# A change to a kernel

A Trainium2 kernel in raw Bass for eight cores. Each change is traced through the code before it is run; then its result is given, and at the end why.

## The inputs

From the reference program:

~~~python
D_MODEL = 1024
BATCH = 1
SEQ = 1024
DEPTH = 2
CHUNK = 64
HEAD_DIM = 64
A_HEADS = 8
A_LEFT_CHUNKS = 8
A_MAX_REL = 256
B_Q_HEADS = 8
B_KV_HEADS = 2
B_GROUP = B_Q_HEADS // B_KV_HEADS
B_WINDOW = 128
B_LEFT_CHUNKS = B_WINDOW // CHUNK - 1
ROPE_THETA = 10000.0
RMS_EPS = 1e-6
WIDTH_A = A_HEADS * HEAD_DIM
WIDTH_B = B_Q_HEADS * HEAD_DIM
KV_WIDTH_B = B_KV_HEADS * HEAD_DIM
SPLITS = (WIDTH_A, WIDTH_A, WIDTH_A, WIDTH_A, WIDTH_B, KV_WIDTH_B, KV_WIDTH_B, WIDTH_B, D_MODEL, D_MODEL)
D_IN = sum(SPLITS)
kernel_name = "hybrid_chunked_relbias_swa_sink_gated_merge"
_drawn_inputs = setup_inputs
def setup_inputs(seed: int = 0) -> dict:
    key = jax.random.key(seed)
    ks = jax.random.split(key, 10)
    x = jax.random.normal(ks[0], (BATCH, SEQ, D_MODEL), jnp.float32)
    offsets = jax.random.randint(ks[1], (BATCH,), 0, 100000, dtype=jnp.int32)
    positions = offsets[:, None] + jnp.arange(SEQ, dtype=jnp.int32)[None, :]
    norm_g = 1.0 + 0.05 * jax.random.normal(ks[2], (DEPTH, D_MODEL), jnp.float32)
    w_in = jax.random.normal(ks[3], (DEPTH, D_MODEL, D_IN), jnp.float32) * D_MODEL ** -0.5
    rel_bias = 0.5 * jax.random.normal(ks[4], (DEPTH, A_HEADS, 2 * A_MAX_REL + 1), jnp.float32)
    sinks = 0.5 * jax.random.normal(ks[5], (DEPTH, B_Q_HEADS), jnp.float32)
    w_a_out = jax.random.normal(ks[6], (DEPTH, WIDTH_A, D_MODEL), jnp.float32) * WIDTH_A ** -0.5
    w_b_out = jax.random.normal(ks[7], (DEPTH, WIDTH_B, D_MODEL), jnp.float32) * WIDTH_B ** -0.5
    w_out = jax.random.normal(ks[8], (DEPTH, D_MODEL, D_MODEL), jnp.float32) * D_MODEL ** -0.5
    final_g = 1.0 + 0.05 * jax.random.normal(ks[9], (D_MODEL,), jnp.float32)
    return {"x": x, "positions": positions, "norm_g": norm_g, "w_in": w_in,
            "rel_bias": rel_bias, "sinks": sinks, "w_a_out": w_a_out,
            "w_b_out": w_b_out, "w_out": w_out, "final_g": final_g}
def setup_inputs(seed=0):
    import zlib
    import numpy as np
    out = dict(_drawn_inputs(seed))
    spreads = {}
    factors = {'norm_g': 6.359, 'sinks': 8.0}
    for name, (base, spread) in spreads.items():
        noise = np.random.default_rng([zlib.crc32(name.encode()), seed]).standard_normal(out[name].shape)
        drawn = base * np.exp(spread * noise) if base else spread * noise
        out[name] = __import__('jax').numpy.asarray(drawn.astype(out[name].dtype))
    for name, factor in factors.items():
        out[name] = (out[name] * factor).astype(out[name].dtype)
    return out
~~~

## The kernel

This version passes the check below. Parts that the changes do not touch are left out, as marked.

~~~python
from collections import namedtuple
from contextlib import ExitStack
import concourse.bass as bass
import numpy as np
from concourse import mybir
F32 = mybir.dt.float32
F32R = mybir.dt.float32r
I32 = mybir.dt.int32
ACT = mybir.ActivationFunctionType
ALU = mybir.AluOpType
CORES = 8
P = 128
DEPTH = 2
SEQ = 1024
D = 1024
CHUNK = 64
HD = 64
HEADS = 8
LEFT = {"A": 4, "B": 1}
A_MAX_REL = 256
WIDTH = HEADS * HD
KV_HEADS = 2
KVW = KV_HEADS * HD
HALF = HD // 2
ROPE_THETA = 10000.0
EPS = 1e-6
SCALE = HD ** -0.5
BIG = 1e30
PAD = -2.0 ** 93
KC = D // P
ST = SEQ // P
HP = HEADS // 2
COL = dict(zip(("qA", "kA", "vA", "zA", "qB", "kB", "vB", "zB", "gA", "gB"),
               np.cumsum([0, WIDTH, WIDTH, WIDTH, WIDTH, WIDTH, KVW, KVW, WIDTH, D]).tolist()))
QT = ([3, 4, 5, 6, 7], [7])
KT = ([0, 1, 2, 3, 4, 5, 6, 7], [3, 4, 5, 6, 7])
KBT = ([2, 3, 4, 5, 6, 7], [6, 7])
NQ = [len(q) * P for q in QT]
NA = 3
NB = 5 * P
HT = ([3, 4, 5, 6, 7, 0, 1, 2], [3, 4, 5, 6, 7])
HT0 = (0, len(HT[0]))
ROOTS = [(0, [3], 1), (0, [4], 2), (0, [5], 3), (0, [6, 7], 5), (0, [0, 1, 2], 8),
         (1, [3, 4, 5], 26), (1, [6, 7], 28), (2, [7], 32)]
ROOT1 = 5
SW = (LEFT["A"] + 1) * P
TW = 2 * A_MAX_REL + 1
EXT = SW + P - 1
TAB_STEPS = 17
MASK_STEPS = 13
PI2 = (6.25, 135 / 2 ** 12, 237 / 2 ** 20)
PI2 += (2 * np.pi - sum(PI2),)
Unit = namedtuple("Unit", "g i l which p u m keys")
def plan_units():
    units = []
    for l in range(DEPTH):
        i = 0
        for which in "AB":
            for p in range(HP):
                for u in (range(2) if which == "A" else [None]):
                    for m in QT[l]:
                        keys = list(range(max(0, m - LEFT[which]), m + 1))
                        units.append(Unit(len(units), i, l, which, p, u, m, keys))
                        i += 1
    return units
UNITS = plan_units()
OF_LAYER = [[t for t in UNITS if t.l == l] for l in range(DEPTH)]
END = [OF_LAYER[l][-1].g + 1 for l in range(DEPTH)]
FIRST_B = [[t for t in OF_LAYER[l] if t.which == "B"][0].i for l in range(DEPTH)]
def parts_of(t):
    if t.which == "B":
        return [(0, 2)]
    return [(0, len(t.keys))] if len(t.keys) <= 4 else [(0, 3), (3, len(t.keys) - 3)]
GROUP0 = np.cumsum([0] + [len(parts_of(t)) for t in UNITS]).tolist()
BLOCKS = [[("vA", 0), ("vA", 1), ("kA", 0), ("qA", 0), ("kA", 1), ("qA", 1), ("kA", 2), ("qA", 2), ("vA", 2), ("vA", 3),
           ("kA", 3), ("qA", 3), ("kB", 0), ("vB", 0)] + [("qB", i) for i in range(4)] + [("zA", i) for i in range(4)] +
          [("zB", i) for i in range(4)] + [(k, i) for i in range(KC) for k in ("gA", "gB", "ab")] +
          [("out", i) for i in range(KC)],
          [("vA", i) for i in range(4)] + [("qA", i) for i in range(4)] + [("kA", 0), ("kA", 1)] + [("kB", 0), ("vB", 0)] +
          [("qB", 0), ("qB", 1), ("kA", 2), ("kA", 3), ("qB", 2), ("qB", 3)] + [("zA", i) for i in range(4)] +
          [("zB", i) for i in range(4)] + [("gA", i) for i in range(KC)] + [("gB", i) for i in range(KC)] +
          [("ab", i) for i in range(KC)] + [("out", i) for i in range(KC)]]
NW = len(BLOCKS[0])
W = {(l, *b): l * NW + i for l in range(DEPTH) for i, b in enumerate(BLOCKS[l])}
def block_id(n):
    kind, i = BLOCKS[n // NW][n % NW]
    return {"ab": 42, "out": 42 + KC}[kind] + i if kind in ("ab", "out") else COL[kind] // P + i
SLOTS = 8
OUT1 = W[1, "out", 0]
def slot(n):
    if n < 18:
        return n % 4
    if n < NW:
        return (2, 3, 4, 5, 0, 1)[(n - 18) % 6]
    if n < OUT1:
        return (n - NW) % SLOTS
    return SLOTS + n - OUT1 if n < OUT1 + 4 else n - OUT1 - 2
FORMER, held = {}, {}
for n in range(2 * NW):
    FORMER[n] = held.get(slot(n))
    held[slot(n)] = n
Piece = namedtuple("Piece", "n l kind a b blocks tiles")
PIECES, PN = [], {}
def add_piece(l, kind, a, b, blocks, tiles):
    PN[l, kind, a, b] = len(PIECES)
    PIECES.append(Piece(len(PIECES), l, kind, a, b, [W[(l, *x)] for x in blocks], tiles))
    return len(PIECES) - 1
def v_pieces(l, half, tiles):
    return [add_piece(l, "V", half, t, [("vA", 2 * half), ("vA", 2 * half + 1)], [t]) for t in tiles]
def k_pieces(l, p, parts=None):
    return [add_piece(l, "K", p, i, [("kA", p)], [None]) for i in parts or range(3 if l == 0 else 2)]
def q_pieces(p):
    return [add_piece(0, "Q", p, i, [("qA", p)], [None]) for i in range(2)]
def kv_pieces(l):
    return [add_piece(l, "KV", 0, a, [("kB", 0), ("vB", 0)], [a, a + 1]) for a in KBT[l][::2]]
def qb_pieces(l, half):
    tiles = ([3, 4], [5, 6], [7]) if l == 0 else ([7],)
    return [add_piece(l, "QB", half, i, [("qB", 2 * half), ("qB", 2 * half + 1)], ts) for i, ts in enumerate(tiles)]
def z_pieces(l):
    if l == 0:
        return [add_piece(0, "Z", b, i, [("zA", b) if b < 4 else ("zB", b - 4)], [None]) for b in range(8) for i in range(2)]
    return [add_piece(1, "Z2", f, 0, [("zA", 2 * f), ("zA", 2 * f + 1)] if f < 2 else
                      [("zB", 2 * f - 4), ("zB", 2 * f - 3)], [7]) for f in range(4)]
FILL = [{}, {}]
def spread(l, pieces, first, last, ahead=0):
    chunks = [(n, c) for n in pieces for c in range(KC * len(PIECES[n].tiles))]
    steps, rest = last - first + 1, len(chunks) - ahead
    for s in range(-1 if ahead else 0, steps):
        some = chunks[:ahead] if s < 0 else chunks[ahead + rest * s // steps:ahead + rest * (s + 1) // steps]
        for n in sorted({n for n, _ in some}):
            of = [c for m, c in some if m == n]
            FILL[l].setdefault(first + s, []).append((n, of[0], of[-1] + 1))
V_FIRST = [v_pieces(0, 0, HT[0]), None]
spread(0, k_pieces(0, 0), -2, -2)
spread(0, q_pieces(0), -1, -1)
spread(0, k_pieces(0, 1) + q_pieces(1), 0, 8, KC - 1)
spread(0, k_pieces(0, 2) + q_pieces(2), 10, 18)
spread(0, v_pieces(0, 1, [0, 1, 2, 3]), 20, 22)
spread(0, v_pieces(0, 1, [4, 5]) + k_pieces(0, 3, [0]) + v_pieces(0, 1, [6]) + k_pieces(0, 3, [1]) + v_pieces(0, 1, [7]) +
       k_pieces(0, 3, [2]) + q_pieces(3), 23, 28)
spread(0, kv_pieces(0) + qb_pieces(0, 0), 30, 37)
spread(0, qb_pieces(0, 1), 40, 44)
spread(0, z_pieces(0), 45, 61)
V_FIRST[1] = [n for t in HT[1] for half in range(2) for n in v_pieces(1, half, [t])]
QA = [add_piece(1, "QA", half, 0, [("qA", 2 * half), ("qA", 2 * half + 1)], [7]) for half in range(2)]
spread(1, QA, -2, -2)
spread(1, k_pieces(1, 0), -1, -1)
spread(1, k_pieces(1, 1), 0, 0)
spread(1, kv_pieces(1), 1, 1)
spread(1, qb_pieces(1, 0), 2, 2)
spread(1, k_pieces(1, 2), 2, 2)
spread(1, k_pieces(1, 3), 3, 3)
spread(1, qb_pieces(1, 1), 4, 4)
Z2 = z_pieces(1)
G2 = [add_piece(1, "G2", br, c, [("gAgB"[2 * br:2 * br + 2], 2 * c), ("gAgB"[2 * br:2 * br + 2], 2 * c + 1)], [7])
      for br in range(2) for c in range(4)]
for i, n in enumerate(Z2 + G2):
    spread(1, [n], 5 + i, 5 + i)
STAGED = ("KV", "QB", "QA", "Z2")
STEP0 = (-2, -2)
LAG_T, LAG_V, LAG_Y = 2, 3, 4
STEPS = [len(OF_LAYER[0]) + LAG_Y, len(OF_LAYER[1]) + LAG_Y + 2]
ENDS = {}
for l in range(DEPTH):
    for s, some in FILL[l].items():
        for n, _, c in some:
            if c == KC * len(PIECES[n].tiles):
                ENDS[n] = s
OUT_AT, latest = {}, [-99, -99]
for x in PIECES:
    if x.n in ENDS:
        latest[x.l] = OUT_AT[x.n] = max(latest[x.l], ENDS[x.n] + (x.kind in STAGED))
def rank(kinds):
    no, out = 0, {}
    for x in PIECES:
        if x.kind in kinds:
            no += 1
            out[x.n] = no
    return out
OUT_NO = rank(("V", "K", "Q", "KV", "QB", "QA", "Z"))
STAGE_NO, ROPE_NO = rank(STAGED), rank(("KV", "QB"))
KV_NO, G2_NO, Z2_NO = rank(("KV",)), rank(("G2",)), rank(("Z2",))
def staged_at(l, s):
    return [x.n for x in PIECES if x.l == l and x.kind in STAGED and ENDS.get(x.n) == s]
def out_at(l, s):
    return [x.n for x in PIECES if x.l == l and OUT_AT.get(x.n) == s]
def lo_at(l, s):
    return [x.n for x in PIECES if x.l == l and x.n in OUT_NO and x.n in OUT_AT and
            OUT_AT[x.n] + (l == 0 and OUT_AT[x.n] >= 0) == s]
FIRST_USE, LAST_PIECE = {}, {}
for x in PIECES:
    for n in x.blocks:
        LAST_PIECE[n] = x.n
for l in range(DEPTH):
    for s in sorted(FILL[l], reverse=True):
        for n, c, _ in FILL[l][s]:
            if c == 0:
                for w in PIECES[n].blocks:
                    FIRST_USE[w] = s
SPLIT_AT = [{}, {}]
for n, s in ((6, 2), (7, 4), (8, 8), (9, 12), (10, 19), (11, 24), (12, 26), (13, 27), (14, 30), (15, 32), (16, 37), (17, 38),
             (18, 41), (19, 42), (20, 46), (21, 47), (22, 49), (23, 50), (24, 52), (25, 53), (26, 56), (27, 58), (28, 60)):
    SPLIT_AT[0].setdefault(s, []).append(n)
LATE0 = 29
LATE1 = W[1, "ab", 0]
BEFORE1 = W[1, "kA", 1]
for n in range(BEFORE1, LATE1):
    SPLIT_AT[1].setdefault(max(FIRST_USE[n] - 2, -2), []).append(n)
EARLY = 6
def release_step(n):
    return ENDS.get(LAST_PIECE.get(FORMER[n]), -9)
LOAD_AT = [{}, {}]
for n in range(EARLY, LATE0):
    s = max(release_step(n), 42 if n in (20, 21) else -9)
    LOAD_AT[0].setdefault(max(s, -1), []).append(n)
LOADS1 = W[1, "qA", 2]
for n in range(LOADS1, OUT1):
    LOAD_AT[1].setdefault(max(release_step(n), -1), []).append(n)
LOAD_AT[1][12] += range(OUT1, OUT1 + 4)
BIAS_BUFS = 3
BRANCH_ORDER = ((0, 0), (1, 0), (0, 1), (1, 1), (2, 0), (2, 1), (3, 0), (3, 1))
O_UNITS = ([(c, t) for c in range(4) for t in ([3, 4, 5], [6, 7])], [(c, [7]) for c in range(4)])
def last_unit(l, b):
    which, p = "AB"[b // HP], b % HP
    return [t for t in OF_LAYER[l] if t.which == which and t.p == p][-1].i
GATE_AT = [{}, {}]
for l in range(DEPTH):
    for b in range(2 * HP):
        z = OUT_AT[PN[0, "Z", b, 1]] if l == 0 else OUT_AT[PN[1, "Z2", b // 2, 0]]
        GATE_AT[l].setdefault(max(z + 1, last_unit(l, b) + LAG_Y), []).append(b)
def build(nc, x, positions, norm_g, weights, rel_bias, sinks, final_g, rope_freq, pad, out):
    ctx = ExitStack()
    with ctx:
        base = (nc.sbuf_base + 1023) // 1024 * 1024 - 512
        def at(name, shape, dt, kb):
            return nc.alloc_sbuf_tensor_at(name, shape, dt, offset=base + int(kb * 1024))
        def sem(name):
            return ctx.enter_context(nc.semaphore(name))
        def wait(eng, s, value):
            if value > 0:
                eng.wait_ge(s, value)
        hTb = [at(f"hTb{i}", [P, KC, NB], F32R, 20 * i) for i in range(2)]
        hTa = [at(f"hTa{i}", [P, KC, NA * P], F32R, 40 + 12 * i) for i in range(2)]
        h_f = [at(f"h_f{i}", [P, KC, NB], F32, 20 * i) for i in range(2)]
        w_hi = at("w_hi", [P, SLOTS, KC, P], F32R, 64)
        w_lo = at("w_lo", [P, SLOTS, KC, P], F32R, 112)
        w_raw = at("w_raw", [P, SLOTS, KC, P], F32, 112)
        wx_raw = at("wx_raw", [P, 4, KC, P], F32, 156)
        xt = at("xt", [P, ST, D], F32, 156)
        xr = at("xr", [P, NB // P, D], F32, 136)
        xs7 = at("xs7", [P, D], F32, 108)
        junk = [at("junk0", [P, 2, D], F32, 128), at("junk1", [P, 2, 256], F32, 60), at("junk2", [P, 2, 256], F32, 102)]
        table = at("table", [DEPTH * HEADS, TW], F32, 136)
        ext = at("ext", [DEPTH * HEADS, EXT], F32, 141)
        norm_row = [at("norm_row0", [P, D], F32, 96), at("norm_row1", [P, D], F32, 182)]
        k_st = [[[at(f"k0{q}{u}", [P, SEQ], F32R, (128, 160)[q] + 4 * u) for u in range(2)] for q in range(2)],
                [[at(f"k1{q}{u}", [P, NB], F32R, 40 + 5 * q + 2.5 * u) for u in range(2)] for q in range(HP)]]
        q_st = [[[at(f"q0{q}{u}", [P, 2, NB], F32R, (136, 168)[q] + 5 * u) for u in range(2)] for q in range(2)]]
        q1_st = at("q1_st", [P, HEADS, 2, P], F32R, 144)
        v_st = [at("v_st0", [P, ST, 2, 4, HD], F32R, 80), at("v_st1", [P, NB // P, HP, 4, HD], F32R, 156)]
        v_late = [at(f"v_late{i}", [P, 2, 4, HD], F32R, (96, 98, 100, 156)[i]) for i in range(NA + 1)]
        qb_st = [[at(f"qb0{i}", [P, 4, NB], F32R, (136, 160)[i]) for i in range(2)],
                 [at(f"qb1{i}", [P, 4, P], F32R, 60 + 2 * i) for i in range(2)]]
        kb_st = [at("kb0", [P, KV_HEADS, 2, 6 * P], F32R, 40), at("kb1", [P, KV_HEADS, 2, 2 * P], F32R, 96)]
        vb_st = [at("vb0", [P, 6, KV_HEADS, 3, HD], F32R, 52), at("vb1", [P, 2, KV_HEADS, 3, HD], F32R, 183.5)]
        pt = [at(f"pt{i}", [P, 5, 2, P], F32R, 102 + 5 * i) for i in range(2)]
        ptb = [at(f"ptb{i}", [P, 2, 2, 2, P], F32R, 102 + 5 * i) for i in range(2)]
        s_buf = [[at(f"s0{i}", [P, SW], F32, 146 + 2.5 * i) for i in range(4)],
                 [at(f"s1{i}", [P, SW], F32, 176 + 2.5 * i) for i in range(3)]]
        bias = [at(f"bias{i}", [P, SW], F32, 188 + 2.5 * i) for i in range(BIAS_BUFS)]
        rc = [at("rc0", [P, 512], F32, 80), at("rc1", [P, 256], F32, 100)]
        rs = [at("rs0", [P, 512], F32, 82), at("rs1", [P, 256], F32, 186.5)]
        ya = at("ya", [P, HP, NB], F32, 178)
        yb = at("yb", [P, HP, NB], F32, 88)
        z_act = [at(f"z_act{i}", [P, NB], F32, 170 + 2.5 * i) for i in range(2)]
        yg = [[at("yg_hi", [P, KC, NB], F32R, 136), at("yg_lo", [P, KC, NB], F32R, 156)],
              None]
        mg = [[at("mg0_hi", [P, KC, NB], F32R, 40), at("mg0_lo", [P, KC, NB], F32R, 88)],
              at("mg1", [P, KC, P], F32, 144)]
        gate = [at(f"gate{i}", [P, NB], F32, 188 + 2.5 * i) for i in range(2)]
        merged = [at("merged0", [P, NB], F32, 193), at("merged1", [P, NB], F32, 60)]
        y1, z_row, merged_row = [h_f[0][:, :, i * P:i * P + P] for i in (0, 1, 3)]
        gate_row = [h_f[1][:, :, i * P:i * P + P] for i in (1, 2)]
        g_row = at("g_row", [P, D], F32, 60)
        y_fin = at("y_fin", [P, D], F32, 188)
        corner = at("corner", [P, 2, CHUNK], F32, 195.5)
        pad_bc = at("pad_bc", [P, SEQ], F32R, 196)
        pad_f = at("pad_f", [P, SEQ], F32, 196)
        mask_b = at("mask_b", [P, 6, P], F32, 200)
        cos_t = at("cos_t", [P, ST, HALF], F32, 203)
        sin_t = at("sin_t", [P, ST, HALF], F32, 204)
        ident = at("ident", [P, P], F32, 205)
        ones = at("ones", [P, P], F32R, 205.5)
        small = at("small", [P, 320], F32, 206)
        nsink = small[:, 16:32]
        part_sq = small[:, 32:128].rearrange("p (l m c) -> p l m c", l=3, c=4)
        ssq, rms, rstd, rsq = [small[:, 128 + 24 * i:152 + 24 * i].rearrange("p (l m) -> p l m", l=3)
                               for i in range(4)]
        nmax, esum, rinv = [small[:, 224 + 16 * i:240 + 16 * i].rearrange("p (i u) -> p i u", u=2) for i in range(3)]
        warm = small[:, 272:274]
        pos_i = at("pos_i", [P, ST], I32, 207.25)
        pos_f = at("pos_f", [P, ST], F32, 207.28125)
        freq = at("freq", [P, HALF], F32, 207.3125)
        ang = at("ang", [P, 2, ST * HALF], F32, 96)
        turns = at("turns", [P, ST * HALF], F32, 98)
        turns_i = at("turns_i", [P, ST * HALF], I32, 99)
        wrap = at("wrap", [P, ST * HALF], F32, 100)
        acc = ctx.enter_context(nc.psum_tensor("acc", [P, 8, 512], F32))
        ext_dram = nc.dram_tensor("ext_dram", [DEPTH * HEADS, EXT + 1], F32, kind="Internal").ap()
        bias_dram = nc.dram_tensor("bias_dram", [DEPTH * HEADS, P, SW], F32, kind="Internal").ap()
        def flat(i):
            return acc[:, 2 * i:2 * i + 2, :].rearrange("p b c -> p (b c)")
        x_in = [sem(f"x_in{m}") for m in range(ST)]
        x_res = [sem(f"x_res{m}") for m in range(ST)]
        w_in = [sem(f"w_in{i}") for i in range(SLOTS + 4)]
        bias_in = [sem(f"bias_in{i}") for i in range(BIAS_BUFS)]
        bias_out = [sem(f"bias_out{i}") for i in range(3)]
        (table_in, rope_in, sinks_in, norm_in, pad_in, gain_in, out_s, ext_ready, ext_out, ident_s, tab, tab_act, no_sq,
         masks_set, bias_set, hi_act, hi_pool, lo_pool, lo_dve, sq_done, ms_in, ms_done, rt_done, rs_done,
         xs_done, ht_ps, ht_hi, ht_lo, pj_done, pj_hi, pj_out, rope_m, rope_o, rt_ps, vb_hi, z2_tanh, z2_out, g2_out,
         qk_done, sk_done, mx_done, ex_done, ri_done, pr_done, tr_done, ph_done, pl_done, av_done, y_half, y_mid, y_done,
         zy_done, yg_h, yg_l, g_done, sig_done, yo_done, mm_done, mt_ps, mg_h, mg_l, o_done, x_new, fin_y) = [
             sem(n) for n in (
                 "table_in rope_in sinks_in norm_in pad_in gain_in out_s ext_ready ext_out ident_s tab tab_act no_sq "
                 "masks_set bias_set hi_act hi_pool lo_pool lo_dve sq_done ms_in ms_done rt_done rs_done "
                 "xs_done ht_ps ht_hi ht_lo pj_done pj_hi pj_out rope_m rope_o rt_ps vb_hi z2_tanh z2_out g2_out "
                 "qk_done sk_done mx_done ex_done ri_done pr_done tr_done ph_done pl_done av_done y_half y_mid y_done "
                 "zy_done yg_h yg_l g_done sig_done yo_done mm_done mt_ps mg_h mg_l o_done x_new fin_y").split()]
        def hi_engine(n):
            return "act" if n <= 1 or (n >= BEFORE1 - 4 and n % 2) else "pool"
        def lo_engine(n):
            return "dve" if n <= 1 or (n >= BEFORE1 - 4 and n % 2) else "pool"
        SPLIT_ORDER = list(range(BEFORE1)) + [n for s in sorted(SPLIT_AT[1]) for n in SPLIT_AT[1][s]]
        NTH = {n: i for i, n in enumerate(SPLIT_ORDER)}
        def so_far(engine, n):
            return sum(engine(a) == engine(n) for a in SPLIT_ORDER[:NTH[n] + 1])
        def hi_done(n):
            return {"act": hi_act, "pool": hi_pool}[hi_engine(n)], so_far(hi_engine, n)
        def split_done(n):
            return {"dve": lo_dve, "pool": lo_pool}[lo_engine(n)], so_far(lo_engine, n)
        def landed(n):
            return w_in[slot(n)], 16 * sum(slot(a) == slot(n) for a in range(n + 1))
        def w_pair(n, k):
            return [w[:, slot(n):slot(n) + 2, k, :] for w in (w_hi, w_lo)]
        def whole_pair(n, k):
            s = slot(n)
            return w_raw[:, s:s + 2, k, :] if s < SLOTS else wx_raw[:, s - SLOTS:s - SLOTS + 2, k, :]
        def w_one(n, k):
            return [w[:, slot(n), k, :] for w in (w_hi, w_lo)]
        def w_parts(n):
            s = slot(n)
            return w_raw[:, s], w_hi[:, s], w_lo[:, s]
        def used(n):
            if n in LAST_PIECE:
                return pj_done, LAST_PIECE[n] + 1
            l, i = divmod(n, NW)
            kind, b = BLOCKS[l][i]
            if kind in ("gA", "gB"):
                return g_done, 2 * b + (kind == "gB") + 1
            if kind == "ab":
                return yo_done, 2 * b + 2 if l == 0 else 2 * KC + BRANCH_ORDER.index((b // 2, 1)) + 1
            return o_done, max(f for f, u in enumerate(O_UNITS[0]) if u[0] == b // 2) + 1
        def x_tile(l, t):
            return xt[:, (t - NA) % ST, :] if l == 0 else xr[:, t - NA, :]
        def h_rows(t):
            if t < NA:
                return [h[:, :, t * P:t * P + P] for h in hTa]
            return [h[:, :, (t - NA) * P:(t - NA + 1) * P] for h in hTb]
        def h_cols(half):
            return [h[:, :, 320 * half:320 * half + 320] for h in hTb]
        def halves(ap):
            return ap.rearrange("p (n c) -> p n c", n=2)
        def bank(n):
            return acc[:, 5 + n % 3, :]
        def turned(n):
            return bank(n).rearrange("p (b s) -> p b s", b=2)
        def rows_of(u):
            return slice(u * HD, u * HD + HD)
        def s_of(t):
            return s_buf[t.l][t.i % len(s_buf[t.l])]
        def s_pair(t):
            return s_of(t)[:, 0:528].rearrange("p (u c) -> p u c", u=2)
        def scores_psum(t):
            if t.which == "A":
                return flat(0)[:, P:P + len(t.keys) * P]
            return acc[:, t.i % 2, :].rearrange("p (u c) -> p u c", u=2)
        def head(t):
            return t.l * HEADS + 2 * t.p + t.u
        def tr_bank(g):
            return acc[:, 2 + g % 2, :]
        def y_place(t, u):
            cols = slice((t.m - QT[t.l][0]) * P, (t.m - QT[t.l][0] + 1) * P)
            if t.l == 1:
                return y1[rows_of(u), t.p + (HP if t.which == "B" else 0), :]
            return (ya if t.which == "A" else yb)[rows_of(u), t.p, cols]
        def y_block(l, b):
            if l == 1:
                return y1[:, b, :]
            return ya[:, b, :] if b < HP else yb[:, b - HP, :]
        def v_tile(l, half, t):
            if l == 1:
                return v_st[1][:, t - NA, 2 * half:2 * half + 2]
            return v_late[t] if half == 1 and t <= NA else v_st[0][:, t]
        def v_piece(t, m):
            return PN[t.l, "V", t.p // 2, m]
        def k_cols(x):
            if x.l == 1:
                return slice(320 * x.b, 320 * x.b + 320)
            return slice(0, NA * P) if x.b == 0 else slice(NA * P + 320 * (x.b - 1), NA * P + 320 * x.b)
        def k_moving(x):
            return [h[:, :, :] for h in hTa] if x.l == 0 and x.b == 0 else h_cols(x.b - (x.l == 0))
        def k_buffer(x):
            return k_st[x.l][x.a % 2 if x.l == 0 else x.a]
        def branch_psum(c, br):
            return acc[:, ((0, 1), (2, 5))[br][c % 2], 0:256]
        def merge_psum(c):
            return acc[:, 3 + c % 2, 0:256]
        def o_psum(l, f):
            return flat(f % 4) if l == 0 else acc[:, (6, 7, 0, 1)[f], :]
        GA, BA, GB, BB = [acc[:, 2 * i:2 * i + 2, 0:320] for i in (0, 1, 3, 2)]
        BIAS_HEADS = DEPTH * HEADS
        A_UNITS = [t for t in UNITS if t.which == "A"]
        def last_of_head(h):
            return [t for t in A_UNITS if head(t) == h][-1]
        def first_of_head(h):
            return [t for t in A_UNITS if head(t) == h][0]
        def last_of_pair(l, which, p):
            return [t for t in UNITS if (t.l, t.which, t.p) == (l, which, p)][-1]
# ... lines 429 to 445 left out
            def load_x(l, t):
                sp.dma_start(x_tile(l, t), x_v[:, t, :]).then_inc((x_in, x_res)[l][t], 16)
            def load_bias(h):
                sp.wait_ge(bias_out[0 if h < BIAS_BUFS else 1 if h < HEADS else 2], 16)
                sp.dma_start(bias[h % BIAS_BUFS][:, :], bias_dram[h]).then_inc(bias_in[h % BIAS_BUFS], 16)
            def bias_rows(i, first, end):
                src = bass.AP(ext_dram.tensor, first * (EXT + 1) + P - 1, [[EXT + 1, end - first], [-1, P], [1, SW]])
                sp.dma_start(bias_dram[first:end], src).then_inc(bias_out[i], 16)
# ... lines 454 to 525 left out
            def split_hi(n):
                if hi_engine(n) == "pool":
                    raw, hi, _ = w_parts(n)
                    pool.wait_ge(*landed(n))
                    pool.tensor_scalar(hi, raw, 1.0, 1.0, ALU.mult, ALU.mult).then_inc(hi_pool, 1)
            def split_lo(n):
                if lo_engine(n) == "pool":
                    raw, hi, lo = w_parts(n)
                    pool.wait_ge(*hi_done(n))
                    pool.tensor_tensor(lo, raw, hi.bitcast(F32), ALU.subtract).then_inc(lo_pool, 1)
            def split(n):
                split_hi(n)
                split_lo(n)
            n_masks = [0]
            def step(ins):
                n_masks[0] += 1
                ins.then_inc(masks_set, 1)
                pool.wait_ge(masks_set, n_masks[0])
            def masks():
                early = slice(0, CHUNK)
                step(pool.memset(ones[:, :].bitcast(F32), 1.0))
                step(pool.memset(corner[:, :, :], 0.0))
                step(pool.memset(corner[CHUNK:P, 0, :], -BIG))
                step(pool.memset(corner[early, 1, :], -BIG))
                step(pool.memset(mask_b[:, 0:5, :], -BIG))
                step(pool.memset(mask_b[:, 5, :], 0.0))
                step(pool.memset(mask_b[early, 5, CHUNK:P], -BIG))
            def padding():
                pool.wait_ge(pad_in, 16)
                step(pool.tensor_scalar(pad_bc[:, :], pad_f[:, :], 1.0, 1.0, ALU.mult, ALU.mult))
                for i, m in enumerate(QT[0]):
                    step(pool.tensor_scalar(mask_b[0:CHUNK, i, CHUNK:P], pad_bc[0:CHUNK, m * P - CHUNK:m * P].bitcast(F32),
                                            1.0, 1.0, ALU.mult, ALU.mult))
                assert n_masks[0] == MASK_STEPS
            def corners(h):
                b = bias[h % BIAS_BUFS][:, :]
                pool.wait_ge(bias_in[h % BIAS_BUFS], 16 * (h // BIAS_BUFS + 1))
                ends = b.rearrange("p (n c) -> p n c", c=CHUNK)[:, 0:SW // CHUNK:SW // CHUNK - 1, :]
                pool.tensor_tensor(ends, ends, corner[:, :, :], ALU.add).then_inc(bias_set, 1)
            def sinks_of(t):
                former = t.g - len(s_buf[t.l])
                if t.i >= len(s_buf[t.l]):
                    pool.wait_ge(tr_done, GROUP0[former + 1])
                h = t.l * HEADS + 2 * t.p
                pool.tensor_copy(s_pair(t)[:, :, 2 * P:2 * P + 1], nsink[:, h:h + 2].unsqueeze(2)).then_inc(sk_done, 1)
# ... lines 571 to 614 left out
            steps(1)
        @block.tensor
        def _(pe):
            def mm3(dst, stat, mov, first, last):
                pe.matmul(dst, stat[0], mov[0], start=first, stop=False)
                pe.matmul(dst, stat[0], mov[1], start=False, stop=False)
                return pe.matmul(dst, stat[1], mov[0], start=False, stop=last)
            def h_transposes(l, i):
                pe.wait_ge(xs_done, HT0[l] + i + 1)
                if i >= 2:
                    pe.wait_ge(ht_lo, HT0[l] + i - 1)
                elif l == 1:
                    pe.wait_ge(x_new, 5 + i)
                t = HT[l][i]
                src = xs7[:, :] if l == 1 and t == QT[1][0] else x_tile(l, t)
                for k in range(KC):
                    mm = pe.transpose(flat(i % 2)[:, k * P:k * P + P], src[:, k * P:k * P + P], ident[:, :])
                mm.then_inc(ht_ps, 1)
            def bank_free(n):
                x, m = PIECES[n], n - 3
                if m < 0:
                    return
                if PIECES[m].l != x.l:
                    pe.wait_ge(x_new, 7 if n % 3 == 0 else 8)
                elif m in OUT_NO:
                    pe.wait_ge(pj_out, OUT_NO[m])
                elif m in Z2_NO:
                    pe.wait_ge(z2_out, Z2_NO[m])
                else:
                    pe.wait_ge(g2_out, G2_NO[m])
            def piece(n, first, end):
                x = PIECES[n]
                if first == 0:
                    for w in x.blocks:
                        pe.wait_ge(*split_done(w))
                    bank_free(n)
                for c in range(first, end):
                    j, k = divmod(c, KC)
                    if x.tiles[0] is None:
                        mov = k_moving(x) if x.kind == "K" else h_cols(x.b)
                        mm = mm3(bank(n)[:, 0:mov[0].shape[2]], w_one(x.blocks[0], k), [v[:, k, :] for v in mov],
                                 k == 0, k == KC - 1)
                    else:
                        t = x.tiles[j]
                        if c == 0 and x.kind == "V" and n in V_FIRST[x.l]:
                            pe.wait_ge(ht_lo, HT0[x.l] + HT[x.l].index(t) + 1)
                        mm = mm3(bank(n)[:, 256 * j:256 * j + 256], [v[:, k, :] for v in h_rows(t)],
                                 w_pair(x.blocks[0], k), k == 0, k == KC - 1)
                if end == KC * len(x.tiles):
                    mm.then_inc(pj_done, 1)
            def turn(n):
                x = PIECES[n]
                pe.wait_ge(rope_o, STAGE_NO[n])
                wide = P if x.kind == "KV" else 2 * P
                for cb in range(wide // P):
                    for j in range(len(x.tiles)):
                        mm = pe.transpose(turned(n)[:, cb, j * P:j * P + P],
                                          rc[x.l][:, j * wide + cb * P:j * wide + cb * P + P], ident[:, :])
                mm.then_inc(rt_ps, 1)
            def qk(t):
                if t.g == END[0]:
                    pe.wait_ge(ht_lo, HT0[1] + len(HT[1]))
                if t.i == 0 and t.l == 0:
                    pe.wait_ge(masks_set, MASK_STEPS)
                    pe.wait_ge(ht_lo, len(HT[0]))
                if t.which == "A":
                    if t.m == QT[t.l][0] and t.u == 0:
                        pe.wait_ge(pj_out, OUT_NO[PN[0, "Q", t.p, 1]] if t.l == 0 else
                                   max(OUT_NO[PN[1, "QA", t.p // 2, 0]], OUT_NO[PN[1, "K", t.p, 1]]))
                    wait(pe, mx_done, t.g)
                    if t.l == 0:
                        q = q_st[0][t.p % 2][t.u][:, :, (t.m - NA) * P:(t.m - NA + 1) * P]
                        k = k_st[0][t.p % 2][t.u]
                    else:
                        q, k = q1_st[:, 2 * t.p + t.u], k_st[1][t.p][t.u]
                    own, k0 = (len(t.keys) - 1) * P, (t.keys[0] - KT[t.l][0]) * P
                    for a, b in ((0, 384), (384, own + P)):
                        dst = scores_psum(t)[:, a:b]
                        pe.matmul(dst, q[:, 0, :], k[:, k0 + a:k0 + b], start=True, stop=False)
                        if a < own:
                            end = min(b, own)
                            pe.matmul(scores_psum(t)[:, a:end], ones[:, :], pad_bc[:, t.keys[0] * P + a:t.keys[0] * P + end],
                                      start=False, stop=False)
                        mm = pe.matmul(dst, q[:, 1, :], k[:, k0 + a:k0 + b], start=False, stop=True)
                    mm.then_inc(qk_done, 1)
                    return
                if t.m == QT[t.l][0] and t.p % 2 == 0:
                    half = t.p // 2
                    last = PN[t.l, "QB", half, 2 if t.l == 0 else 0]
                    pe.wait_ge(pj_out, max(OUT_NO[last], OUT_NO[PN[t.l, "KV", 0, 6]]))
                wait(pe, mx_done, t.g if t.i == FIRST_B[t.l] else t.g - 1)
                kv, k0 = t.p // 2, (t.keys[0] - KBT[t.l][0]) * P
                rows = slice((t.m - QT[t.l][0]) * P, (t.m - QT[t.l][0] + 1) * P)
                for u in range(2):
                    q = qb_st[t.l][t.p // 2][:, 2 * (t.p % 2) + u, rows]
                    for part in range(2):
                        mm = pe.matmul(scores_psum(t)[:, u, :], q, kb_st[t.l][:, kv, part, k0:k0 + 2 * P],
                                       start=part == 0, stop=part == 1)
                mm.then_inc(qk_done, 1)
            def tr(t):
                pe.wait_ge(pr_done, t.g + 1)
                for i, (first, k) in enumerate(parts_of(t)):
                    g = GROUP0[t.g] + i
                    wait(pe, pl_done, g - 1)
                    if t.which == "A":
                        for j in range(k):
                            a = (first + j) * P
                            mm = pe.transpose(tr_bank(g)[:, j * P:j * P + P], s_of(t)[:, a:a + P], ident[:, :])
                    else:
                        for j in range(2):
                            for u in range(2):
                                mm = pe.transpose(tr_bank(g)[:, (2 * j + u) * P:(2 * j + u + 1) * P],
                                                  s_pair(t)[:, u, j * P:j * P + P], ident[:, :])
                    mm.then_inc(tr_done, 1)
            def av(t):
                pe.wait_ge(pl_done, GROUP0[t.g + 1])
                wait(pe, y_done, t.g)
                if t.which == "A":
                    pe.wait_ge(pj_out, max(OUT_NO[v_piece(t, m)] for m in t.keys))
                    for j, m in enumerate(t.keys):
                        v = v_tile(t.l, t.p // 2, m)[:, t.p % 2, 2 * t.u:2 * t.u + 2, :].rearrange("p i c -> p (i c)")
                        mm = pe.matmul(acc[:, 4, 0:256], v, pt[t.g % 2][:, j, :, :], start=j == 0,
                                       stop=j == len(t.keys) - 1)
                else:
                    for u in range(2):
                        for j, m in enumerate(t.keys):
                            v = vb_st[t.l][:, m - KBT[t.l][0], t.p // 2, 1 - u:3 - u, :].rearrange("p i c -> p (i c)")
                            mm = pe.matmul(acc[:, 4, 256 * u:256 * u + 256], v, ptb[t.g % 2][:, j, :, u, :],
                                           start=j == 0, stop=j == 1)
                mm.then_inc(av_done, 1)
            def steps(l):
                units = OF_LAYER[l]
                for s in range(STEP0[l], STEPS[l]):
                    if 0 <= s < len(units):
                        qk(units[s])
                    if l == 1:
                        for n in staged_at(l, s - 1):
                            turn(n)
                    for n, first, end in FILL[l].get(s, ()):
                        piece(n, first, end)
                    if l == 0:
                        for n in staged_at(l, s - 1):
                            turn(n)
                    if 0 <= s - LAG_T < len(units):
                        tr(units[s - LAG_T])
                    if 0 <= s - LAG_V < len(units):
                        av(units[s - LAG_V])
            def gates_and_branches():
                pe.wait_ge(mx_done, END[0])
                pe.wait_ge(pl_done, GROUP0[END[0]])
                pe.wait_ge(pj_out, max(v for n, v in OUT_NO.items() if PIECES[n].l == 0))
                for i in range(KC):
                    for br, name in enumerate(("gA", "gB")):
                        n = W[0, name, i]
                        pe.wait_ge(*split_done(n))
                        wait(pe, sig_done, 2 * (i - 1) + br + 1)
                        for h in range(2):
                            mov = h_cols(h)
                            for k in range(KC):
                                mm = mm3((GA, GB)[br][:, h, :], w_one(n, k), [v[:, k, :] for v in mov], k == 0, k == KC - 1)
                        mm.then_inc(g_done, 1)
                    n = W[0, "ab", i]
                    pe.wait_ge(*split_done(n))
                    if i == 0:
                        pe.wait_ge(y_done, END[0])
                        pe.wait_ge(yg_l, 2 * HP)
                    for br in range(2):
                        wait(pe, mm_done, 3 * (i - 1) + br + 1)
                        for h in range(2):
                            for k in range(4):
                                mov = [v[:, 4 * br + k, 320 * h:320 * h + 320] for v in yg[0]]
                                mm = mm3((BA, BB)[br][:, h, :], w_one(n, 4 * br + k), mov, k == 0, k == 3)
                        mm.then_inc(yo_done, 1)
            def out_products():
                for f, (c, tiles) in enumerate(O_UNITS[0]):
                    n = W[0, "out", 2 * c]
                    pe.wait_ge(*split_done(n))
                    pe.wait_ge(*split_done(n + 1))
                    if f < 4:
                        pe.wait_ge(*((sig_done, 2 * 7 + 1) if f == 0 else (mm_done, 3 * 7 + (1 if f == 1 else 2))))
                    else:
                        pe.wait_ge(x_new, f - 3)
                    for j, t in enumerate(tiles):
                        rows = slice((t - NA) * P, (t - NA + 1) * P)
                        for k in range(KC):
                            if f == 0 and j == 0:
                                pe.wait_ge(mg_l, k + 1)
                            mm = mm3(o_psum(0, f)[:, 256 * j:256 * j + 256], [v[:, k, rows] for v in mg[0]], w_pair(n, k),
                                     k == 0, k == KC - 1)
                    mm.then_inc(o_done, 1)
            pe.wait_ge(ident_s, 2)
            h_transposes(0, 0)
            piece(V_FIRST[0][0], 0, KC)
            h_transposes(0, 1)
            h_transposes(0, 2)
            for i in range(1, len(HT[0])):
                piece(V_FIRST[0][i], 0, KC)
                if i + 2 < len(HT[0]):
                    h_transposes(0, i + 2)
            steps(0)
            gates_and_branches()
            out_products()
            h_transposes(1, 0)
            h_transposes(1, 1)
            for i in range(len(HT[1])):
                for half in range(2):
                    piece(V_FIRST[1][2 * i + half], 0, KC)
                if i + 2 < len(HT[1]):
                    h_transposes(1, i + 2)
            steps(1)
            pe.wait_ge(mx_done, END[1])
            pe.wait_ge(pl_done, GROUP0[END[1]])
            pe.wait_ge(y_done, END[1])
            pe.wait_ge(g2_out, len(G2))
            def merge_transposes(c):
                pe.wait_ge(mm_done, 3 * (KC + c) + 3)
                if c >= 2:
                    pe.wait_ge(mg_h, KC + c - 1)
                for i in range(2):
                    mm = pe.transpose(merge_psum(c)[:, i * P:i * P + P], merged_row[:, 2 * c + i, :], ident[:, :])
                mm.then_inc(mt_ps, 1)
            def out_row(f, chunks):
                n = OUT1 + 2 * O_UNITS[1][f][0]
                if chunks[0] == 0:
                    pe.wait_ge(*landed(n))
                    pe.wait_ge(*landed(n + 1))
                    if f >= 2:
                        pe.wait_ge(mm_done, 3 * (KC + 4))
                for k in chunks:
                    pe.wait_ge(mg_h, KC + k // 2 + 1)
                    mm = pe.matmul(o_psum(1, f)[:, 0:256], mg[1][:, k, :], whole_pair(n, k), start=k == 0, stop=k == KC - 1)
                return mm
            for c, br in BRANCH_ORDER:
                n = LATE1 + 2 * c
                pe.wait_ge(*landed(n))
                pe.wait_ge(*landed(n + 1))
                pe.wait_ge(zy_done, 2 * HP + 4 * br + 4)
                if c >= 2:
                    pe.wait_ge(mm_done, 3 * (KC + c - 2) + br + 1)
                for k in range(4):
                    mm = pe.matmul(branch_psum(c, br), y1[:, 4 * br + k, :], whole_pair(n, 4 * br + k), start=k == 0, stop=k == 3)
                mm.then_inc(yo_done, 1)
                if br == 1 and c >= 2:
                    merge_transposes(c - 2)
            merge_transposes(2)
            out_row(0, range(4))
            merge_transposes(3)
            out_row(0, range(4, KC)).then_inc(o_done, 1)
            for f in range(1, 4):
                out_row(f, range(KC)).then_inc(o_done, 1)
        @block.scalar
        def _(act):
            copy = ACT.Copy
            n_squares = [0]
            def squares(l, t, c0, cols, part):
                wait(act, sq_done, n_squares[0] - 1)
                n_squares[0] += 1
                act.activation(junk[l][:, n_squares[0] % 2, 0:cols], x_tile(min(l, 1), t)[:, c0:c0 + cols], ACT.Square,
                               accum_out=part_sq[:, l, t, part:part + 1]).then_inc(sq_done, 1)
            def root(i):
                l, tiles, _ = ROOTS[i]
                at_ = slice(tiles[0], tiles[-1] + 1)
                act.wait_ge(ms_done, i + 1)
                act.activation(rms[:, l, at_], ssq[:, l, at_], ACT.Sqrt).then_inc(rt_done, 1)
            def split_hi(n):
                if hi_engine(n) == "act":
                    raw, hi, _ = w_parts(n)
                    act.wait_ge(*landed(n))
                    act.activation(hi, raw, copy).then_inc(hi_act, 1)
            def h_hi(l, i):
                t, no = HT[l][i], HT0[l] + i
                act.wait_ge(ht_ps, no + 1)
                act.activation(h_rows(t)[0], flat(i % 2).rearrange("p (k s) -> p k s", k=KC), copy).then_inc(ht_hi, 1)
            def evac_hi(n):
                x, ps = PIECES[n], bank(n)
                if x.kind in STAGED:
                    act.wait_ge(rt_ps, STAGE_NO[n])
                else:
                    act.wait_ge(pj_done, n + 1)
                if x.kind == "V":
                    if x.l == 0 and x.a == 1 and x.tiles[0] <= NA:
                        act.wait_ge(tab_act, 2)
                    elif x.l == 0 and x.a == 1:
                        act.wait_ge(av_done, last_of_pair(0, "A", 1).g + 1)
                    src = ps[:, 0:256].rearrange("p (j u c) -> p j u c", j=2, u=2)
                    ins = act.activation(v_tile(x.l, x.a, x.tiles[0])[:, :, 0:4:3, :], src, copy)
                elif x.kind == "K":
                    if x.l == 0 and x.a >= 2:
# ... lines 903 to 941 left out
            def z2_out_of(n):
                f = PIECES[n].a
                act.wait_ge(rt_ps, STAGE_NO[n])
                act.activation(z_row[:, 2 * f:2 * f + 2, :], turned(n)[:, :, 0:P], copy, scale=0.5).then_inc(z2_out, 1)
            def g2_out_of(n):
                x = PIECES[n]
                act.wait_ge(pj_done, n + 1)
                act.activation(gate_row[x.a][:, 2 * x.b:2 * x.b + 2, :],
                               bank(n)[:, 0:256].rearrange("p (k s) -> p k s", k=2), ACT.Tanh, scale=0.5).then_inc(g2_out, 1)
# ... lines 951 to 973 left out
            def p_hi(t):
                wait(act, av_done, t.g - 1)
                for i, (first, k) in enumerate(parts_of(t)):
                    g = GROUP0[t.g] + i
                    act.wait_ge(tr_done, g + 1)
                    if t.which == "A":
                        dst, src = pt[t.g % 2][:, first:first + k, 0, :], tr_bank(g)[:, 0:k * P].rearrange("p (n c) -> p n c", c=P)
                    else:
                        dst, src = ptb[t.g % 2][:, :, 0, :, :], tr_bank(g).rearrange("p (j u c) -> p j u c", j=2, u=2)
                    act.activation(dst, src, copy).then_inc(ph_done, 1)
            def y_out(t):
                act.wait_ge(av_done, t.g + 1)
                for u in [t.u] if t.which == "A" else range(2):
                    c0 = 0 if t.which == "A" else 256 * u
                    ins = act.activation(y_place(t, u), acc[rows_of(1 - u), 4, c0:c0 + P], copy)
                ins.then_inc(y_half, 1)
            def gated_hi(b):
                act.wait_ge(zy_done, b + 1)
                act.activation(yg[0][0][:, b, :], y_block(0, b), copy, scale=0.5).then_inc(yg_h, 1)
            def steps(l):
                units = OF_LAYER[l]
                for s in range(STEP0[l], STEPS[l]):
                    if 0 <= s < len(units):
                        exps(units[s])
                    if l == 1:
                        for n in out_at(l, s):
                            {"Z2": z2_out_of, "G2": g2_out_of}.get(PIECES[n].kind, evac_hi)(n)
                        for n in staged_at(l, s):
                            staged_hi(n)
                    if 0 <= s - LAG_T < len(units):
# ... lines 1004 to 1006 left out
                    if l == 0:
                        for n in out_at(l, s):
                            evac_hi(n)
                        for n in staged_at(l, s):
                            staged_hi(n)
                    for n in SPLIT_AT[l].get(s, ()):
# ... lines 1013 to 1077 left out
        def _(dve):
# ... lines 1079 to 1110 left out
            def bias_rows():
                dve.wait_ge(table_in, 16)
                far = SW - CHUNK * 2 + P - 1 - A_MAX_REL
                dve.tensor_scalar(ext[:, 0:far], table[:, TW - 1:TW].to_broadcast([DEPTH * HEADS, far]),
                                  1 / SCALE, None, ALU.mult).then_inc(ext_ready, 1)
                dve.tensor_scalar(ext[:, far:EXT], table[:, TW - 1:TW - 1 - (EXT - far):-1], 1 / SCALE, None,
                                  ALU.mult).then_inc(ext_ready, 1)
# ... lines 1118 to 1134 left out
            def over_rms(l, i):
                t = HT[l][i]
                dst = xs7[:, :] if l == 1 and t == QT[1][0] else x_tile(l, t)
                dve.scalar_tensor_tensor(out=dst, in0=x_tile(l, t), scalar=rstd[:, l, t:t + 1], in1=norm_row[l][:, :],
                                         op0=ALU.mult, op1=ALU.mult).then_inc(xs_done, 1)
            def h_lo(l, i):
                hi, lo = h_rows(HT[l][i])
                dve.wait_ge(ht_hi, HT0[l] + i + 1)
                dve.tensor_tensor(lo, flat(i % 2).rearrange("p (k s) -> p k s", k=KC), hi.bitcast(F32),
                                  ALU.subtract).then_inc(ht_lo, 1)
            def split_lo(n):
                if lo_engine(n) == "dve":
                    raw, hi, lo = w_parts(n)
                    dve.wait_ge(*hi_done(n))
                    dve.tensor_tensor(lo, raw, hi.bitcast(F32), ALU.subtract).then_inc(lo_dve, 1)
# ... lines 1150 to 1247 left out
            def recips(t):
                i = t.g % 8
                heads = slice(0, 1 if t.which == "A" else 2)
                dve.wait_ge(ex_done, t.g + 1)
                dve.reciprocal(rinv[:, i, heads], esum[:, i, heads]).then_inc(ri_done, 1)
# ... lines 1253 to 1273 left out
            def gating(l, b):
                which, p = "AB"[b // HP], b % HP
                if l == 0:
                    dve.wait_ge(pj_out, OUT_NO[PN[0, "Z", b, 1]])
                else:
                    dve.wait_ge(z2_out, b // 2 + 1)
                dve.wait_ge(y_done, last_of_pair(l, which, p).g + 1)
                y = y_block(l, b)
                dve.tensor_tensor(y, y, z_act[b % 2][:, :] if l == 0 else z_row[:, b, :], ALU.mult).then_inc(zy_done, 1)
            def gated_lo(b):
                hi, lo = [v[:, b, :] for v in yg[0]]
                dve.wait_ge(yg_h, b + 1)
                dve.scalar_tensor_tensor(out=lo, in0=y_block(0, b), scalar=0.5, in1=hi.bitcast(F32),
                                         op0=ALU.mult, op1=ALU.subtract).then_inc(yg_l, 1)
            def steps(l):
                units = OF_LAYER[l]
                for s in range(STEP0[l], STEPS[l]):
# ... lines 1291 to 1297 left out
                    for n in lo_at(l, s):
                        evac_lo(n)
                    for n in staged_at(l, s - (l == 0)):
                        staged(n)
                    if l == 0 and 0 <= s < len(units):
# ... lines 1303 to 1410 left out
def kernel(x, positions, norm_g, w_in, rel_bias, sinks, w_a_out, w_b_out, w_out, final_g):
    import concourse.bacc as _bacc
    from concourse.bass_utils import run_bass_kernel_spmd as _run
    def blocks(w):
        w = np.asarray(w)
        return w.reshape(DEPTH, -1, P, w.shape[2] // P, P).transpose(0, 3, 2, 1, 4)
# ... lines 1417 to 1432 left out
    ap = {name: nc.dram_tensor(name, a.shape, mybir.dt.from_np(a.dtype), kind="ExternalInput").ap()
          for name, a in in_maps[0].items()}
    out = nc.dram_tensor("out", (P, D), F32, kind="ExternalOutput").ap()
# ... lines 1436 to 1440 left out
~~~

## The check

Each version is built for the chip and then run in the instruction-level simulator with its race detector on. The run must end, and the outputs must be finite and agree with the reference within bounds. A version can fail by a data race, a semaphore race, a deadlock, NaN or inf, wrong values, a read of memory that it has not written, or a refusal by the build. The simulator fills memory that was never written with NaN and refuses most reads of bytes that still belong to an earlier tile.

## Change 1, to the kernel above

~~~diff
--- before.py
+++ after.py
@@ -72,7 +72,7 @@
         return [(0, 2)]
     return [(0, len(t.keys))] if len(t.keys) <= 4 else [(0, 3), (3, len(t.keys) - 3)]
 GROUP0 = np.cumsum([0] + [len(parts_of(t)) for t in UNITS]).tolist()
-BLOCKS = [[("vA", 0), ("vA", 1), ("kA", 0), ("qA", 0), ("kA", 1), ("qA", 1), ("kA", 2), ("qA", 2), ("vA", 2), ("vA", 3),
+BLOCKS = [[("vA", 0), ("vA", 1), ("kA", 0), ("qA", 0), ("kA", 1), ("qA", 1), ("kA", 2), ("vA", 2), ("vA", 3), ("qA", 2),
            ("kA", 3), ("qA", 3), ("kB", 0), ("vB", 0)] + [("qB", i) for i in range(4)] + [("zA", i) for i in range(4)] +
           [("zB", i) for i in range(4)] + [(k, i) for i in range(KC) for k in ("gA", "gB", "ab")] +
           [("out", i) for i in range(KC)],
@@ -133,12 +133,10 @@
 V_FIRST = [v_pieces(0, 0, HT[0]), None]
 spread(0, k_pieces(0, 0), -2, -2)
 spread(0, q_pieces(0), -1, -1)
-spread(0, k_pieces(0, 1) + q_pieces(1), 0, 8, KC - 1)
-spread(0, k_pieces(0, 2) + q_pieces(2), 10, 18)
-spread(0, v_pieces(0, 1, [0, 1, 2, 3]), 20, 22)
-spread(0, v_pieces(0, 1, [4, 5]) + k_pieces(0, 3, [0]) + v_pieces(0, 1, [6]) + k_pieces(0, 3, [1]) + v_pieces(0, 1, [7]) +
-       k_pieces(0, 3, [2]) + q_pieces(3), 23, 28)
-spread(0, kv_pieces(0) + qb_pieces(0, 0), 30, 37)
+spread(0, k_pieces(0, 1) + q_pieces(1), 0, 7, KC - 1)
+spread(0, k_pieces(0, 2) + v_pieces(0, 1, [0, 1, 2, 3]) + q_pieces(2), 9, 17)
+spread(0, k_pieces(0, 3) + v_pieces(0, 1, [4, 5, 6, 7]) + q_pieces(3), 20, 27)
+spread(0, kv_pieces(0) + qb_pieces(0, 0), 28, 36)
 spread(0, qb_pieces(0, 1), 40, 44)
 spread(0, z_pieces(0), 45, 61)
 V_FIRST[1] = [n for t in HT[1] for half in range(2) for n in v_pieces(1, half, [t])]
@@ -198,7 +196,7 @@
                 for w in PIECES[n].blocks:
                     FIRST_USE[w] = s
 SPLIT_AT = [{}, {}]
-for n, s in ((6, 2), (7, 4), (8, 8), (9, 12), (10, 19), (11, 24), (12, 26), (13, 27), (14, 30), (15, 32), (16, 37), (17, 38),
+for n, s in ((6, 3), (7, 6), (8, 9), (9, 12), (10, 15), (11, 20), (12, 26), (13, 27), (14, 29), (15, 31), (16, 37), (17, 38),
              (18, 41), (19, 42), (20, 46), (21, 47), (22, 49), (23, 50), (24, 52), (25, 53), (26, 56), (27, 58), (28, 60)):
     SPLIT_AT[0].setdefault(s, []).append(n)
 LATE0 = 29
@@ -752,13 +750,13 @@
                             turn(n)
                     for n, first, end in FILL[l].get(s, ()):
                         piece(n, first, end)
-                    if l == 0:
-                        for n in staged_at(l, s - 1):
-                            turn(n)
                     if 0 <= s - LAG_T < len(units):
                         tr(units[s - LAG_T])
                     if 0 <= s - LAG_V < len(units):
                         av(units[s - LAG_V])
+                    if l == 0:
+                        for n in staged_at(l, s - 1):
+                            turn(n)
             def gates_and_branches():
                 pe.wait_ge(mx_done, END[0])
                 pe.wait_ge(pl_done, GROUP0[END[0]])
~~~

### Trace

1. The diff in order.
 - `BLOCKS[0]`: ("vA",2), ("vA",3), ("qA",2) move from indices 8, 9, 7 to 7, 8, 9. This changes `W`, and through `slot`, `FORMER` and `LAST_PIECE` the weight slots.
 - `spread` calls: K/Q pair 1 in steps 0..7, then K2, V half 1 tiles 0..3 and Q2 in 9..17, then K3, V tiles 4..7 and Q3 in 20..27, KV/QB in 28..36. Piece numbers, `ENDS`, `OUT_AT` and `LOAD_AT` change.
 - `SPLIT_AT[0]`: new steps for blocks 6..8, 10, 11, 14 and 15 (11 at step 20).
 - PE `steps`: for l == 0, `turn` moves behind `tr` and `av`; it touches banks 5..7, `rope_o` and `rt_ps`.

2. Slots after the reorder. For n < 18, `return n % 4`. Blocks 0..11 give 0,1,2,3,0,1,2,3,0,1,2,3. So vA0 is in 0, vA1 in 1, kA2 (6) in 2, vA2 (7) in slot 3, vA3 (8) in slot 0, qA2 (9) in slot 1, kA3 (10) in 2, qA3 (11) in 3. Before, vA2 and vA3 were 8 and 9, slots 0 and 1, adjacent.

3. Question: does any reader need the two V blocks adjacent? A V piece has `tiles` [t], so `piece` takes the else branch and uses `w_pair(x.blocks[0], k)`, which is `w[:, slot(n):slot(n) + 2, k, :] for w in (w_hi, w_lo)`. For n = 7 that is slots 3:5, that is slots 3 and 4. vA3 sits in slot 0. The slice is in bounds (SLOTS = 8), so the build has no shape to refuse: 2 x 128 = 256 columns. The second half of every V half 1 product uses bytes that are not vA3. Other pairs: QB 0 is 14, 15, slots 2, 3; QB 1 is 16, 17, slots 0, 1; KV is 12, 13, slots 0, 1. All are adjacent; only vA2/vA3 breaks.

4. What lies in slot 4? One slot is 8 x 128 x 4 = 4096 bytes. `w_hi` starts at 64, so its slot 4 is 80..84, which is `v_st[0]` tiles 0 and 1, written by the half 0 evacuations. `w_lo` starts at 112, so its slot 4 is 128..132, which is `k_st[0][0][0]` (base 128, 4 KiB). Both have been written by then, with finite numbers, so NaN from unwritten bytes is not the expected sign. vA2's heads stay right while vA3's heads (heads 6 and 7 of A) become wrong: pair 3 values are activations multiplied by activations.

5. Is the PE read at 128..132 ordered with the writers of `k_st[0][0][0]`? `k_buffer` gives `k_st[0][x.a % 2]`, so K pieces of pair 2 write exactly this buffer. The new spread has 24 + 32 + 16 = 72 chunks over 9 steps, 8 each: K2 parts 0, 1, 2 in steps 9, 10, 11, V tile 0 in step 12. The evacuation of part 2 has OUT_AT 11 on ACT, and `lo_at` gives step 12 on DVE. `k_cols` for part 2 is 704:1024, bytes 2816..4096 of the buffer; PE reads k = 5, 6, 7 of `w_lo` slot 4 at bytes 2560..4096.

6. Waits of PE before V tile 0: `split_done` of 7 and 8 (Pool splits), then `bank_free`, `pe.wait_ge(pj_out, OUT_NO[m])` with m = n - 3, that is K2 part 0. Parts 1 and 2 are not covered. qk(12) waits `mx_done` 12, which is unit 11's maximum, while the low half of part 2 is placed in DVE's step 12. In the other direction the evacuation starts on `pj_done` of K2 part 2, which is reached before V tile 0 begins, so it does not wait for V tile 0's reads. The bodies of `evac_hi` and `evac_lo` are partly left out, but their destination and this trigger follow from `k_buffer`, `k_cols` and the printed `pj_done` wait. The Trainium skill says the engines are independent processors, ordered only by semaphores, and that unsynced access to one memory is a hazard. So the read and the write of the same SBUF bytes are unordered: a data race.

7. Can the aliased read also meet a later overwrite? V tiles 1..3 wait for parts 1, 2 and V0 in turn, so for K2 the exposed trip is mainly V tile 0 (and V tile 1 against part 2). That is enough.

8. Block 11's load: `FORMER[11]` = 7, now vA2, whose `LAST_PIECE` is V half 1 tile 7. In the second spread its chunks end at 24 + 32 = 56; with 9 per step that is s = 6, step 26. The load is issued behind `release_step` 26 and its data cannot land before PE step 26. Yet `SPLIT_AT` puts split 11 at step 20, on Pool, with `pool.wait_ge(*landed(n))`. Pool stands there from step 20 until PE step 26. Does PE need Pool meanwhile? qk(26) needs maxima, and tr needs `pr_done`; the engine of `probs` and Pool's loop body are left out. If either depends on Pool's steps 21..26, the run deadlocks. This is possible, and later than step 12.

9. The other split times. Block 8 (former 4, kA1): 40 chunks, 7 ahead, 33 over 8 steps; kA1's 24 end at s = 4, split at 9. Block 9 (former 5, qA1) ends at 7, split 12, used from step 16. Block 10 (former 6) ends at 11, split 15, used at 20. These close.

10. V tile 4 ends at chunk 32, step 23, and `act.wait_ge(av_done, last_of_pair(0, "A", 1).g + 1)` needs av(19), issued by PE in step 22. That closes.

11. The moved `turn`: `tr(s-2)` and `av(s-3)` wait on `pr_done`, `pl_done` and `y_done` of older units, and ACT's `p_hi` stands before its l = 0 evacuations in the loop. The staged piece's bank stays guarded by `pj_out` for piece n + 3. No printed line gives a cycle; the later place of `turn` only delays `rt_ps`.

12. Weighing. The certain fault is `w_pair(7, k)` reading slots 3 and 4. Its first effect, in step 12, is an unordered PE read of `k_st[0][0][0]` bytes against the K2 evacuation. The possible Pool stall comes only from step 20, and the wrong values for vA3's heads would show at the end. The forecast is a data race reported first, with a hang or wrong values as the alternatives.

Verdict before the run: it fails with a data race (chance of passing: 2 in 100).

### Result

The version read memory that it had not written, or went out of bounds.

~~~text
RuntimeError: Attempt to read data for sbuf tensor w_hi_55 (id: 12) accessed memory that's potentially conflicting with
  - v_st0_86 (line 234, 
~~~

## Trying a fix

Steps 3 and 4 found it: the `w_hi` read conflicting with `v_st0` is `w_pair(7, k)` reaching slot 4; the message is cut after line 234. Giving blocks 7, 8, 9 slots 0, 1, 3 restores adjacency, keeps the new order, and makes qA2, not vA2, `FORMER[11]` (step 8).

~~~diff
--- before.py
+++ after.py
@@ -90,5 +90,5 @@
 def slot(n):
     if n < 18:
-        return n % 4
+        return {7: 0, 8: 1, 9: 3}.get(n, n % 4)
     if n < NW:
         return (2, 3, 4, 5, 0, 1)[(n - 18) % 6]
~~~

`w_pair(7, k)` now reads slots 0 and 1. Their former blocks 4 and 5 end at steps 4 and 7, before splits 6 and 9; block 9 follows block 3, and block 11 follows block 9, which ends at 17, before split 20. `FORMER`, `landed` and the loads follow `slot`. The remaining risk is the earlier filling of `v_late` from step 12 and left-out waits around the tables, which the first fault could have hidden. Chance of passing: 77 in 100.

The patched version passed the check.

The run confirms that the slot table is accepted with the new `BLOCKS` order and split steps kept; it was not run on a chip. The patch cures the fault: the pair read finds vA2 and vA3. By `release_step`, block 7 now loads at step 4 instead of -1, block 8 at step 7 instead of 4, and block 13, which now follows vA3, at step 26 instead of 17, before its split at 27. Block 9 loads at -1 instead of 7, and block 11 at 17 instead of 26. The printed code shows no other broken pair.

## Why change 1 failed

Two rules decide the case. The check refuses most reads of bytes that still belong to an earlier tile, here a matmul's read of bytes of `v_st[0]`, through which they were written, and `w_pair` in the code demands that the two blocks of a pair sit in adjacent slots.

Before the change, vA2 and vA3 were blocks 8 and 9, which `n % 4` placed side by side. Slots for n < 18 stop at 3, so no split had written slot 4 by step 12. The first matmul of `mm3` takes `mov[0]`, the `w_hi` pair; that this matmul is the refused reader is likely, from the code.

A chip would be harmed: by the code, the vA3 columns (heads 6 and 7) would be computed with stored V values in place of the high weight parts and stored K values in place of the low ones (not run).

The trace in hindsight. The forecast was wrong, though steps 2 to 4 reached the cause. Step 4 put `w_hi` slot 4 on `v_st[0]` tiles 0 and 1, then said "Both have been written by then, with finite numbers", asking only about NaN. It assumed that a written byte is readable under any name; the check as stated also refuses bytes "that still belong to an earlier tile". Step 3's remark on shapes and bounds holds for the build alone.

Steps 5 to 7 then followed `w_lo` over `k_st[0][0][0]`. Their byte ranges hold, but `mm3` issues `mov[0]` before `mov[1]`, so the `w_hi` read is met first. Step 12 therefore ranked a race ahead of the read that precedes it. No run tested that race.

Step 8's possible stall rested on `FORMER[11]` = 7, vA2, in use until step 26. In the patched version block 7 is still vA2 but lies in slot 0, and `FORMER[11]` is 9, qA2, whose last piece ends in step 17, before the split at 20, so that stall is absent. The aliased `w_lo` read is absent too.

To carry over. When a list order decides buffer slots, check that every two-slot slice such as `w_pair` still finds its two blocks adjacent. If it runs into another tensor's written bytes, test the first operand read against the ownership rule as well as for a race.
